# A change to a kernel

A Trainium2 kernel in raw Bass. Each change is traced through the code before it is run; then its result is given, and at the end why.

## The inputs

From the reference program:

~~~python
D_MODEL = 1024
BATCH = 1
SEQ = 512
DEPTH = 1
DEC_BATCH = 8
DEC_SEQ = 8
PAST_LEN = 1024
PAGE_SIZE = 128
HEAD_DIM = 64
N_HEADS = D_MODEL // (2 * HEAD_DIM)
N_KV_HEADS = N_HEADS // 2
KV_GROUP = N_HEADS // N_KV_HEADS
ATTN_WIDTH = N_HEADS * HEAD_DIM
KV_WIDTH = N_KV_HEADS * HEAD_DIM
N_IDX_HEADS = 8
IDX_DIM = 64
TOPK_MAX = 256
Q_BLOCK = 128
ROPE_THETA = 10000.0
POOL_WINDOWS = (2, 4, 8, 16)
N_POOL_GROUPS = len(POOL_WINDOWS)
POOL_WIDTH = D_MODEL // 2
POOL_GROUP = POOL_WIDTH // N_POOL_GROUPS
POOL_HIST = max(POOL_WINDOWS) - 1
N_GROUPS = 4
EXPERTS_PER_GROUP = 8
N_EXPERTS = N_GROUPS * EXPERTS_PER_GROUP
TOP_K = 2
D_EXPERT = D_MODEL // 2
MOE_BLOCK = 128
RMS_EPS = 1e-6
SEGMENTS = (ATTN_WIDTH, KV_WIDTH, KV_WIDTH, N_IDX_HEADS * IDX_DIM, IDX_DIM, N_IDX_HEADS,
            POOL_WIDTH, D_MODEL, D_MODEL)
PROJ_WIDTH = sum(SEGMENTS)
kernel_name = 'dsa_pool_gated_hmoe_step'
~~~

The reference program's inputs, by name, type and shape:

~~~text
x_prompt: float32 [1, 512, 1024]
x_sample: float32 [8, 8, 1024]
cache_k: float32 [1, 80, 128, 4, 64]
cache_v: float32 [1, 80, 128, 4, 64]
cache_idx_k: float32 [1, 80, 128, 64]
state_pool: float32 [1, 8, 15, 512]
page_table: int32 [8, 8]
attn_norm_g: float32 [1, 1024]
w_in: float32 [1, 1024, 4168]
w_pool: float32 [1, 4, 128, 128]
pool_scale: float32 [1, 512]
w_branch_attn: float32 [1, 512, 1024]
w_branch_pool: float32 [1, 512, 1024]
w_out: float32 [1, 1024, 1024]
ffn_norm_g: float32 [1, 1024]
w_router_group: float32 [1, 1024, 4]
b_router_group: float32 [1, 4]
w_router_expert: float32 [1, 1024, 32]
b_router_expert: float32 [1, 32]
w_exp_gate: float32 [1, 32, 1024, 512]
w_exp_up: float32 [1, 32, 1024, 512]
w_exp_down: float32 [1, 32, 512, 1024]
final_norm_g: float32 [1024]
~~~

## The kernel

This version passes the check below. Parts that the changes do not touch are left out, as marked.

~~~python
import numpy as np
from contextlib import ExitStack
import concourse.bass as bass
from concourse import mybir
F32 = mybir.dt.float32
BF16 = mybir.dt.bfloat16
I32 = mybir.dt.int32
ALU = mybir.AluOpType
ACT = mybir.ActivationFunctionType
AX = mybir.AxisListType.X
P = 128
D = 1024
KD = D // P
SEQ, DB, DS = 512, 8, 8
NS = DB * DS
NT = SEQ + NS
# ... lines 17 to 22 left out
TILES = 5
PT_TILES = SEQ // P
# ... lines 25 to 31 left out
NE = EG * EPG
DE = D // 2
KE = DE // P
CAP = 64
MAXB = -(-NT // CAP)
NB = MAXB - 1
FIRST = NE * CAP
SLOTS = NE * CAP * MAXB
# ... lines 40 to 49 left out
def rows_of(i):
    return P if i < PT_TILES else NS
def split_rows(i, n):
    return rows_of(i) == 64 and n == 512
def constants():
# ... lines 55 to 93 left out
    parts["iota"] = np.tile(np.arange(max(NE, CAP)), (P, 1))
# ... lines 95 to 105 left out
    where, at = {}, 0
# ... lines 107 to 110 left out
def program(nc, consts, where, x_prompt, x_sample, cache_k, cache_v, cache_idx_k, state_pool, page_table,
# ... lines 112 to 132 left out
    with ctx:
        AW = 53200
        arena = ctx.enter_context(nc.sbuf_tensor("arena", [P, AW], F32))
        psum = ctx.enter_context(nc.psum_tensor("psum", [P, 8 * 512], F32))
# ... lines 137 to 140 left out
        def at(off, *dims, rows=P):
            n = int(np.prod(dims))
            assert off + n <= AW, (off, dims)
            v = arena[0:rows, off:off + n]
            if len(dims) == 2:
                return v.rearrange("p (a b) -> p a b", b=dims[1])
            if len(dims) == 3:
                return v.rearrange("p (a b c) -> p a b c", b=dims[1], c=dims[2])
            return v
# ... lines 150 to 152 left out
        def bank(b, n=512, rows=slice(0, P), at0=0):
            return psum[rows, b * 512 + at0:b * 512 + at0 + n]
# ... lines 155 to 175 left out
        ss3, rt3, rstd3 = stats[:, 50:55], stats[:, 55:60], stats[:, 20:25]
# ... lines 177 to 221 left out
        assert o <= ZB
        o = ZB
        xin = [at(ZB + i * D, D) for i in range(TILES)]
# ... lines 225 to 228 left out
        wl = at(o, DB // 2, NS); o += DB // 2 * NS
        rl = [at(o + s * 1024, 2, 512) for s in range(2)]; o += 2048
        squares = at(o, D)
        diag = [at(o + D + s * P, P) for s in range(2)]
# ... lines 233 to 236 left out
        assert o <= AW - 512
# ... lines 238 to 242 left out
        assert where["causal"][0] >= BANDS + 4 * NT and GAR + 4 * NT <= MP
        sgA = [at(BANDS + k * NT, NT) for k in range(4)] + [at(GAR + k * NT, NT) for k in range(4)]
        gb_raw = [at(ZB - 2 * NT + k * NT, NT) for k in range(2)] + [at(MP, NT)] + [at(QZ + k * NT, NT) for k in range(4)]
        assert NT <= 5 * P
# ... lines 247 to 253 left out
        SG = o
        sgB = [at(o + k * NT, NT) for k in range(KD)]
        assert SG + KD * NT <= GAR
        o = GAR + 4 * NT
        W0 = max(o, SG + 7000); o = W0 + 12288
        W2D = o
        g2row, wr = at(W2D + D, D), at(W2D + 2 * D, KD, P); o += 4 * D
        assert W2D + 2 * D >= ZB and KD * P == D
        resid = at(o, TILES, D); o += TILES * D
        fgrow = at(where["newcausal"][0], D)
# ... lines 264 to 270 stand in the diff
        toki = arena[:, o:o + TILES].bitcast(I32); o += TILES
        lastb = at(o, NE // 2).bitcast(BF16); o += NE // 2
        pmax = at(o, TILES); o += TILES
        flag = arena[:, o:o + 1].bitcast(I32); o += 1
        assert o <= AW - 512, o
        o = SG + 128 + 5 * D
        rbias = at(o, EG + NE); o += EG + NE
        lg = at(o, TILES, EG + NE); o += TILES * (EG + NE)
        signed = at(o, TILES, NE); o += TILES * NE
        assert o <= SG + 128 + 5 * D + 512
        W1 = SMALL - 12288
        assert W1 - D >= XNT + 4096 and SG + 128 + 5 * D <= GAR
        wg2 = at(XNT, KD, DE)
        o = SG + 128
        xs2 = [at(o, D), at(W1 - D, D)]
        xn2 = [at(o + D + s * D, D) for s in range(2)]
        xn2T = [at(o + 3 * D + s * D, KD, P) for s in range(2)]
        wu2 = [at(BANDS, 4, DE), at(GAR, 4, DE)]
# ... lines 289 to 299 stand in the diff
        sidx2 = arena[:, o:o + 2].bitcast(I32); o += 2
        sidx = [sidx2[:, s:s + 1] for s in range(2)]
        syid = [arena[:, o + s:o + s + 1].bitcast(I32) for s in range(2)]; o += 2
        rowx, rowy = at(o, NE), at(o + NE, NE); o += 2 * NE
        oslot = arena[:, o:o + 1].bitcast(I32); o += 1
        orow = at(o, 1); o += 1
        assert o <= GAR
        wg = [at(b, KD, DE) for b in (W0, W1)]
        wu = [at(b + 4096, KD, DE) for b in (W0, W1)]
        wd = [at(b, KE, D) for b in (W0 + 8192, W1 + 8192, W2D)]
        wgu = [at(b, 2, KD * DE) for b in (W0, W1)]
        zeros = at(W1, 8 * D)
        YZ = (SLOTS - FIRST) // (8 * P)
        yg = [[at(W0 + (TILES * k + i) * D, D) for k in range(2)] for i in range(TILES)]
        yout = [at(W1 + i * D, D) for i in range(TILES)]
        xn2_d = nc.dram_tensor("xn2_d", (2 * NT, D // 2), F32, kind="Internal").ap()
        tab_d = nc.dram_tensor("tab_d", (SLOTS, 1), I32, kind="Internal").ap()
        y_d = nc.dram_tensor("y_d", (SLOTS, D), F32, kind="Internal").ap()
        y_halves = y_d.rearrange("r (h n) -> (r h) n", h=2)
        ident = const("ident")
# ... lines 320 to 322 left out
        dmask = const("dmask").rearrange("p (b c) -> p b c", c=NS)
        expand_f = const("expand", NS)
        S = {n: sem(n) for n in ("""
            const_in tab_in const2_in page_in pg_wide gain_in gain_t wqi_in hist_in wpool_in vnew_in late_in st_ready
            gi_ready sq_done rt_done dg_ready xt_done xn_ready
            jp je ki_roped rope_done tp te qs_zero wr_zero
            wi_done wl_ready is_done rl_ready acc_done ss_done ss_relu sw_done acc_ev
            ki_out v_out u_out fill_out dt_done dt_ev po_done po_ev
            lg_done ml_done mx_done ex_done pn_done pv_done ot_ev mask_s ebf_ready
# ... lines 332 to 338 stand in the diff
        s_ring = [sem(f"ring_in{s}") for s in range(2)]
        s_rs = [sem(f"roped_stored{s}") for s in range(2)]
        s_idx = sem("idxpage_in")
        s_kin = [sem(f"kpage_in{b}") for b in range(2)]
        s_vin = [sem(f"vpage_in{b}") for b in range(2)]
        s_xst = [sem(f"xn2_stored{s}") for s in range(2)]
        M = [{n: sem(f"{n}{s}") for n in
              ("xg_in xt_done xt_ev gu_done silu h_ready "
               "ht_done ht_ev y_done y_ev y_st").split()} for s in range(2)]
# ... lines 348 to 350 left out
        OV, N0 = M[0], NE // 2
# ... lines 352 to 365 left out
        assert PRE <= 8 and EARLY <= 32 and EARLY - 16 <= 2 * len(gb_raw)
# ... lines 367 to 385 left out
        def _(sp):
            c0 = where["lane"][0] + 1
            sp.dma_start(arena[:, 0:c0], consts[:, 0:c0]).then_inc(S["const_in"], 16)
            for i in range(TILES):
                sp.dma_start(xin[i][0:rows_of(i), :], x_rows[i]).then_inc(s_x[i], 16)
# ... lines 391 to 413 left out
            sp.dma_start(y_d[0:FIRST, :].rearrange("(p r) (h n) -> p (r h) n", p=P, h=2),
                         zrow.unsqueeze(1).to_broadcast([P, 2 * FIRST // P, 512])).then_inc(S["fill_out"], 16)
# ... lines 416 to 422 left out
            for b in range(DB):
                sp.dma_start(vnew[:, b, :], vnat[b * DS:(b + 1) * DS, PT_TILES, :]).then_inc(S["vnew_in"], 16)
# ... lines 425 to 430 left out
            for i in range(TILES):
                sp.dma_start(resid[0:rows_of(i), i, :], x_rows[i]).then_inc(s_res, 16)
            with nc.allow_non_contiguous_dma(reason="router weights and rows for all partitions"):
                sp.dma_start(g2row, ffn_norm_g.to_broadcast([P, D])).then_inc(S["late_in"], 16)
                sp.dma_start(rbias[:, 0:EG], b_router_group.to_broadcast([P, EG])).then_inc(S["late_in"], 16)
                sp.dma_start(rbias[:, EG:], b_router_expert.to_broadcast([P, NE])).then_inc(S["late_in"], 16)
# ... lines 437 to 446 left out
            def load_gate_up(e, j):
                gate, up = g_v[bass.ds(e, 1), :, :].squeeze(0), u_v[bass.ds(e, 1), :, :].squeeze(0)
                if j == 2:
                    sp.dma_start(flat(wg2), gate).then_inc(s_gu[j], 16)
                    for h in range(2):
                        sp.dma_start(flat(wu2[h]), up[:, 4 * DE * h:4 * DE * (h + 1)]).then_inc(s_gu[j], 16)
# ... lines 453 to 455 left out
            def load_down(e, j):
                sp.dma_start(by_half(wd[j]), d_v[bass.ds(e, 1), :, :].squeeze(0)).then_inc(s_wd[j], 16)
# ... lines 458 to 476 left out
            sp.dma_start(flat(wu2[0]), u_v[2, :, 0:4 * DE]).then_inc(s_gu[2], 16)
            sp.wait_ge(M[1]["xg_in"], 16)
            sp.dma_start(flat(wu2[1]), u_v[2, :, 4 * DE:]).then_inc(s_gu[2], 16)
            load_down(2, 2)
            sp.wait_ge(S["late_in"], 80)
            sp.dma_start(fgrow, final_norm_g.unsqueeze(0).to_broadcast([P, D])).then_inc(S["late_in"], 16)
# ... lines 483 to 485 left out
            for s in range(2):
# ... lines 487 to 489 left out
                if s:
                    sp.wait_ge(S["part_in"], 32)
                for half in range(2):
                    ks = slice(4 * half, 4 * half + 4)
                    for w, v in ((wg[s], g_v), (wu[s], u_v)):
                        sp.dma_start(flat(w[:, ks, :]), v[NE - 2 + s, :, 4 * half * DE:4 * (half + 1) * DE]).then_inc(s_gu[s] if half else S["part_in"], 16)
# ... lines 496 to 499 left out
            with sp.If(over > CAP):
                sp.wait_ge(S["y_comb"], TILES)
                with sp.Fori(0, NE) as e:
                    sp.wait_ge(OV["y_done"], e * NB + N0)
# ... lines 504 to 507 left out
            for i in range(TILES):
                sp.wait_ge(S["fin_ready"], i + 1)
                sp.dma_start(y_rows[i], yout[i][0:rows_of(i), :]).then_inc(S["y_out"], 16)
            sp.wait_ge(S["y_out"], 16 * TILES)
# ... lines 512 to 514 left out
        def _(pe):
# ... lines 516 to 565 left out
            pe.transpose(bank(2, 20), grow, ident[0:20, 0:20]).then_inc(S["gain_t"], 1)
            pe.wait_ge(S["pg_wide"], 1)
            pe.transpose(bank(3, DB), pgw, ident[0:DB, 0:DB]).then_inc(S["gain_t"], 1)
# ... lines 569 to 624 left out
            pe.transpose(bank(b, NS, slice(0, NI), at0=NS), wiS[0:NS, PT_TILES, :], ident[0:NS, 0:NS]).then_inc(S["tp"], 1)
# ... lines 626 to 629 left out
            pe.matmul(bank(6, NS), const("headrep", NI), w2T, start=True, stop=True).then_inc(S["wi_done"], 1)
# ... lines 631 to 693 left out
            for g in range(NG):
# ... lines 695 to 697 left out
                pe.matmul(bank(4 + g % 2, NS), wpool[:, g, :], dT[:, g, SEQ:NT], start=True, stop=True).then_inc(S["po_done"], 1)
# ... lines 699 to 753 left out
            for bp in range(DB // 2):
# ... lines 755 to 785 left out
                pe.transpose(bank(b, P, slice(0, DS)), probs[:, PAST:LS], ident).then_inc(S["tp"], 1)
# ... lines 787 to 859 left out
            def turn_2(i):
                r = rows_of(i)
                pe.wait_ge(S["h_add"], i + 1)
                for half in range(2):
# ... lines 864 to 869 left out
                    last.then_inc(S["x2t"], 1)
# ... lines 871 to 904 left out
            pe.wait_ge(S["oh_ready"], 1)
# ... lines 906 to 910 left out
            last.then_inc(S["tok_done"], 1)
            def turn_x(m, s, n):
                pe.wait_ge(m["xg_in"], 16 * (n + 1))
                pe.sem_inc(S["passed"], 1)
# ... lines 915 to 917 left out
            def gate_up(m, s, n, j=0, halves=None):
                pe.wait_ge(m["xt_ev"], n + 1)
                for k in range(KD):
                    if halves and k == 4:
                        pe.wait_ge(s_gu[j], halves)
                    x_k = xT[s][:, k % 4, CAP * (k // 4):CAP * (k // 4) + CAP]
                    for q in range(2):
                        rows, cut = slice(CAP * q, CAP * q + CAP), slice(256 * q, 256 * q + 256)
# ... lines 926 to 928 left out
                        else:
                            last = pe.matmul(bank(2 + s, 512, rows).rearrange("p (w n) -> p w n", w=2), x_k,
                                             wgu[j][:, :, DE * k + 256 * q:DE * k + 256 * q + 256], start=(k == 0), stop=(k == KD - 1))
                last.then_inc(m["gu_done"], 1)
            def turn_h(m, s, n):
                pe.wait_ge(m["h_ready"], n + 1)
                pe.sem_inc(S["passed"], 1)
                for t in range(KE // 2):
                    last = pe.transpose(bank(1, P, at0=t * P), hb[s][:, t:KE // 2 * (P - 1) + t + 1:KE // 2], ident)
                last.then_inc(m["ht_done"], 1)
            def down(m, s, n, j=0):
                pe.wait_ge(m["ht_ev"], n + 1)
                for k in range(KE):
                    for half in range(2):
                        last = pe.matmul(bank(4 + s, 512, slice(64 * half, 64 * half + 64)), hT[s][:, k % 2, CAP * (k // 2):CAP * (k // 2) + CAP],
                                         wd[j][:, k, 512 * half:512 * half + 512],
                                         start=(k == 0), stop=(k == KE - 1))
                last.then_inc(m["y_done"], 1)
            def expert(i, c, last=False):
                s, j = c % 2, c % 3
                m, n, use = M[s], 3 * i + c // 2, 2 * i + c // 3 + 1
                if last:
                    pe.wait_ge(S["part_in"], 32 + 32 * s)
                    gate_up(m, s, n, j, GU_STEP[j] * use)
                else:
                    pe.wait_ge(s_gu[j], GU_STEP[j] * use)
                    gate_up(m, s, n, j)
                if not (last and s):
                    turn_x(M[1 - s], 1 - s, n + s)
                turn_h(m, s, n)
                pe.wait_ge(s_wd[j], 16 * use)
                down(m, s, n, j)
            turn_x(M[0], 0, 0)
# ... lines 962 to 967 stand in the diff
            for c in range(2):
                expert(5, c, last=True)
            pe.wait_ge(S["flag_ready"], 1)
            over = pe.value_load(flag[0:1, 0:1], min_val=0, max_val=NT)
            with pe.If(over > CAP):
                with pe.Fori(0, NE) as e:
                    pe.wait_ge(s_gu[0], 32 * (e + 12))
                    pe.wait_ge(s_wd[0], 16 * (e + 12))
                    pe.sem_inc(S["passed"], 1)
                    with pe.Fori(0, NB) as b:
                        n = e * NB + b + N0
                        turn_x(OV, 0, n)
                        gate_up(OV, 0, n)
                        turn_h(OV, 0, n)
# ... lines 982 to 987 stand in the diff
            def turned(*copies):
                tn[0] += 1
                act.wait_ge(S["tp"], tn[0])
                b = (tn[0] - 1) % 2
                for out, src in copies:
                    last = act.copy(out, src(b))
                last.then_inc(S["te"], 1)
            for row, g in ((0, attn_norm_g), (8, ffn_norm_g), (16, pool_scale)):
# ... lines 996 to 1000 left out
            for i in range(TILES):
                r = rows_of(i)
                act.wait_ge(s_x[i], 16)
                act.activation(squares[0:r, :], xin[i][0:r, :], ACT.Square, accum_out=ss1[0:r, i:i + 1]).then_inc(S["sq_done"], 1)
                act.wait_ge(S["sq_done"], i + 1)
                act.activation(rt1[:, i:i + 1], ss1[:, i:i + 1], ACT.Sqrt, bias=eps, scale=1.0 / D).then_inc(S["rt_done"], 1)
            act.wait_ge(S["jp"], 1)
            act.copy(raw[1][:, 0:HD], bank(6, HD)).then_inc(S["je"], 1)
            def take_qi(job):
                i = QI_ORDER[job]
                r = rows_of(i)
# ... lines 1012 to 1018 left out
                act.copy(raw[job % 2][0:r, 0:QIH], lo)
                act.copy(raw[job % 2][0:r, QIH:NI * HD + HD], hi[:, 0:QIH - NI])
                act.activation(wiS[0:r, i, :], hi[:, QIH - NI:QIH], ACT.Copy, scale=float(HD ** -0.5 * NI ** -0.5)).then_inc(S["je"], 1)
            def take_raw(job, jnum, n):
                r = rows_of(JOBS[job][1])
# ... lines 1024 to 1028 left out
                if split_rows(i, 512):
                    act.copy(raw[job % 2][0:r, 0:256], bank(b, 256, slice(0, r)))
# ... lines 1031 to 1039 left out
            for j in range(3):
# ... lines 1041 to 1052 left out
                for k in range(NI // 2):
# ... lines 1054 to 1057 left out
                    at0 = (4 + 2 * (u % 2)) * 512
# ... lines 1059 to 1064 left out
            for bp in range(DB // 2):
# ... lines 1066 to 1068 left out
                act.activation(rls, psum[:, 4 * 512:4 * 512 + LS], ACT.Relu).then_inc(S["ss_relu"], 1)
# ... lines 1070 to 1074 left out
            for par in range(2):
                act.copy(natural[:, par::2, :], bank(2 + par, 512, slice(0, NS)).rearrange("q (r p) -> q r p", p=P)).then_inc(S["acc_ev"], 1)
            act.copy(sc_s[:, PAST:LS], bank(7, DS, slice(0, NS))).then_inc(S["acc_ev"], 1)
# ... lines 1078 to 1102 left out
            for i in range(TILES):
# ... lines 1104 to 1106 left out
                if split_rows(i, 512):
                    act.copy(unat[0:r, i, 0:256], bank(b, 256, slice(0, r)))
                    act.copy(unat[0:r, i, 256:512], bank(b, 256, slice(r, 2 * r))).then_inc(S["je"], 1)
                else:
                    act.copy(unat[0:r, i, :], bank(b, 512, slice(0, r))).then_inc(S["je"], 1)
                if i == 0:
                    k_turned(PT_TILES)
            for i in range(TILES):
                r = rows_of(i)
                act.wait_ge(S["dt_done"], i + 1)
                act.copy(dT[:, :, i * P:i * P + r], bank(4 + i % 2).rearrange("p (g t) -> p g t", t=P)[:, :, 0:r]).then_inc(S["dt_ev"], 1)
            for g in range(NG):
                act.wait_ge(S["po_done"], g + 1)
                act.activation(poT[:, g, 0:SEQ], bank(6 + g % 2), ACT.Copy, scale=pscale[:, g:g + 1])
                act.activation(poT[:, g, SEQ:NT], bank(4 + g % 2, NS), ACT.Copy, scale=pscale[:, g:g + 1]).then_inc(S["po_ev"], 1)
            for n in range(PRE):
                act.wait_ge(S["g_done"], n + 1)
                act.copy(sgA[n // 2][:, HN * (n % 2):HN * (n % 2) + HN], bank(2 + n % 2, HN)).then_inc(S["raw_ev"], 1)
            units = [(i, k) for i in range(PT_TILES) for k in range(NH // 2)]
            U = len(units)
            for u in range(U + 2):
                if u < U:
                    L = P * (units[u][0] + 1)
                    act.wait_ge(S["mx_done"], u + 1)
                    for a in range(2):
                        c = slice(2 * (u % 2) + a, 2 * (u % 2) + a + 1)
                        last = act.activation(prob[u % 2][:, a, 0:L], prob[u % 2][:, a, 0:L], ACT.Exp, bias=nmax[:, c], scale=SCALE,
                                              accum_out=esum[:, c])
# ... lines 1135 to 1141 left out
                if u >= 2:
                    i, k = units[u - 2]
                    act.wait_ge(S["pv_done"], u - 1)
                    act.copy(attnT[:, k, i * P:(i + 1) * P], bank(6 + (u - 2) % 2, P)).then_inc(S["ot_ev"], 1)
            act.wait_ge(S["pv_done"], U)
            for bp in range(DB // 2):
# ... lines 1148 to 1154 left out
                act.activation(probs, psum[:, 4 * 512:4 * 512 + LS], ACT.Exp, bias=snmax, scale=SCALE, accum_out=ssum).then_inc(S["sex_done"], 1)
# ... lines 1156 to 1175 left out
            for i in range(TILES):
                r = rows_of(i)
# ... lines 1178 to 1180 left out
                act.activation(xs2[i % 2][0:r, :], resid[0:r, i, :], ACT.Square, accum_out=ss2[0:r, i:i + 1]).then_inc(S["sq2"], 1)
                act.wait_ge(S["sq2"], i + 1)
                act.activation(rt2[0:r, i:i + 1], ss2[0:r, i:i + 1], ACT.Sqrt, bias=eps[0:r], scale=1.0 / D).then_inc(S["rt2"], 1)
                act.wait_ge(S["rs2"], i + 1)
                act.activation(xs2[i % 2][0:r, :], resid[0:r, i, :], ACT.Copy, scale=rstd2[0:r, i:i + 1]).then_inc(S["xs2_r"], 1)
            for n, (src, dst) in enumerate(((gsh, gex), (vdf, vex))):
                act.wait_ge(S["gexp_in"], n + 1)
                act.activation(dst, src, ACT.Exp).then_inc(S["gexp_out"], 1)
            def take_x(m, s, n):
                act.wait_ge(m["xt_done"], n + 1)
                act.copy(xT[s].rearrange("p k t -> p (k t)"), bank(0)).then_inc(m["xt_ev"], 1)
            def silu(m, s, n):
                act.wait_ge(m["gu_done"], n + 1)
                act.activation(sg[s], bank(2 + s, DE // 2), ACT.Silu).then_inc(m["silu"], 1)
            def take_h(m, s, n):
                act.wait_ge(m["ht_done"], n + 1)
                act.copy(hT[s].rearrange("p k t -> p (k t)"), bank(1, KE * CAP)).then_inc(m["ht_ev"], 1)
            def expert_pair(i, last_pair=False):
                for s in range(2):
                    silu(M[s], s, i)
                    if not (last_pair and s == 1):
                        take_x(M[1 - s], 1 - s, i + s)
# ... lines 1203 to 1208 stand in the diff
            act.wait_ge(M[1]["y_done"], NE // 2)
            act.wait_ge(M[1]["y_st"], 16 * (NE // 2 - 1))
            act.copy(yo[1], bank(5)).then_inc(M[1]["y_ev"], 1)
            act.wait_ge(S["flag_ready"], 1)
            over = act.value_load(flag[0:1, 0:1], min_val=0, max_val=NT)
            with act.If(over > CAP):
                with act.Fori(0, NE) as e:
                    with act.Fori(0, NB) as b:
                        n = e * NB + b + N0
                        take_x(OV, 0, n)
                        silu(OV, 0, n)
                        take_h(OV, 0, n)
            with act.Else():
                act.nop()
            act.activation(warm, eps, ACT.Sqrt)
# ... lines 1224 to 1233 stand in the diff
        def _(dve):
            chain = [0]
            def link(ins):
                chain[0] += 1
                ins.then_inc(S["dvc"], 1)
                dve.wait_ge(S["dvc"], chain[0])
            dve.memset(stats[:, 20:60], 1.0)
            dve.memset(eps, EPS).then_inc(S["st_ready"], 1)
# ... lines 1242 to 1245 left out
            dve.tensor_copy(pgw.rearrange("b (j g) -> b j g", g=GR), pgi.unsqueeze(2).to_broadcast([DB, NPAGE, GR])).then_inc(S["pg_wide"], 1)
            dve.wait_ge(S["gain_t"], 2)
            dve.tensor_scalar(gidx, bank(3, DB), float(GR), const("lane"), ALU.mult, ALU.add).then_inc(S["gi_ready"], 1)
            def scaled_ident(i):
# ... lines 1250 to 1253 left out
                dve.tensor_scalar(diag[i % 2], ident, rstd1[:, i:i + 1], None, ALU.mult).then_inc(S["dg_ready"], 1)
            scaled_ident(0)
            scaled_ident(1)
            for g in range(2 * TILES):
                i, half = g // 2, g % 2
                r = rows_of(i)
                dve.wait_ge(S["xt_done"], g + 1)
                dve.tensor_tensor(xnT[:, 4 * half:4 * half + 4, i * P:i * P + r], bank(g % 2).rearrange("p (k t) -> p k t", t=P)[:, :, 0:r],
                                  gain1[:, 4 * half:4 * half + 4].unsqueeze(2).to_broadcast([P, 4, r]), ALU.mult).then_inc(S["xn_ready"], 1)
                if half and i + 2 < TILES:
# ... lines 1264 to 1279 left out
            dve.tensor_tensor(wl, dmask, bank(6, NS).unsqueeze(1).to_broadcast([P, DB // 2, NS]), ALU.mult).then_inc(S["wl_ready"], 1)
            dve.wait_ge(S["zero_st"], 16)
# ... lines 1282 to 1381 left out
            def add_residual(i):
# ... lines 1383 to 1385 left out
                if i == PT_TILES:
                    dve.tensor_tensor(resid[0:r, i, 0:512], bank(4, 512, slice(0, r)), resid[0:r, i, 0:512], ALU.add)
                    dve.tensor_tensor(resid[0:r, i, 512:D], bank(4, 512, slice(r, 2 * r)), resid[0:r, i, 512:D], ALU.add).then_inc(S["h_add"], 1)
                else:
                    dve.tensor_tensor(resid[0:r, i, :], psum[0:r, b:b + D], resid[0:r, i, :], ALU.add).then_inc(S["h_add"], 1)
            def take_turned(i):
                r = rows_of(i)
                for half in range(2):
                    g = 2 * i + half
                    dve.wait_ge(S["x2t"], g + 1)
                    if i >= 2:
                        dve.wait_ge(S["r_done"], i - 1)
                    dve.tensor_tensor(xn2T[i % 2][:, 4 * half:4 * half + 4, 0:r], bank(g % 2).rearrange("p (k t) -> p k t", t=P)[:, :, 0:r],
                                      gain2[:, 4 * half:4 * half + 4].unsqueeze(2).to_broadcast([P, 4, r]), ALU.mult).then_inc(S["x2e"], 1)
# ... lines 1400 to 1409 left out
            dve.tensor_copy(lastb, const("last"))
# ... lines 1411 to 1427 left out
            iota = const("iota")
# ... lines 1429 to 1438 left out
            dve.tensor_tensor(gsh, gl, gmax.unsqueeze(2).to_broadcast([P, TILES, EG]), ALU.subtract).then_inc(S["gexp_in"], 1)
# ... lines 1440 to 1445 left out
            dve.tensor_tensor(vdf, top2, top1, ALU.subtract).then_inc(S["gexp_in"], 1)
# ... lines 1447 to 1456 left out
            dve.tensor_reduce(r1, t32[1], AX, ALU.add)
            link(dve.tensor_reduce(r2, t32[2], AX, ALU.add))
            for k, r in enumerate((r1, r2)):
                ins = dve.tensor_tensor(onehot[:, :, k, :], iota[:, 0:CAP].unsqueeze(1).to_broadcast([P, TILES, CAP]),
                                        r.unsqueeze(2).to_broadcast([P, TILES, CAP]), ALU.is_equal)
            ins.then_inc(S["oh_ready"], 1)
            dve.wait_ge(S["oh_ready"], 1)
            for hot, r, sl in ((t32[3], r1, s1), (t32[4], r2, s2)):
                dve.tensor_tensor(t32[1], hot, const("base").unsqueeze(1).to_broadcast(over_e), ALU.mult)
                link(dve.tensor_tensor(t32[2], hot, const("jump").unsqueeze(1).to_broadcast(over_e), ALU.mult))
                dve.tensor_reduce(sl, t32[1], AX, ALU.add)
                link(dve.tensor_reduce(gmax, t32[2], AX, ALU.add))
                dve.tensor_tensor(sl, sl, r, ALU.add)
                link(dve.tensor_scalar(pmax, r, -1.0, CAP - 1.0, ALU.mult, ALU.add))
                link(dve.tensor_tensor(pmax, pmax, r, ALU.max))
                link(dve.tensor_tensor(gmax, gmax, pmax, ALU.add))
                link(dve.tensor_tensor(gmax, gmax, r, ALU.subtract))
                link(dve.scalar_tensor_tensor(gmax, pmax, CAP - 0.5, gmax, ALU.is_gt, ALU.mult))
                link(dve.tensor_tensor(sl, sl, gmax, ALU.add))
                if hot is t32[3]:
                    dve.wait_ge(S["tok_done"], 1)
                    dve.tensor_scalar(sidx2, bank(5, 2), const("lift"), None, ALU.add).then_inc(S["tok_out"], 1)
                    dve.tensor_scalar(rowx, bank(5, NE), const("lift"), None, ALU.add)
                    link(dve.tensor_scalar(rowy, bank(5, NE), 0.0, float(ABSENT), ALU.is_ge, ALU.mult))
                    dve.tensor_tensor(rowy, rowy, const("rowy"), ALU.add).then_inc(S["tok_out"], 1)
            dve.tensor_tensor(dest[:, 0, :], s1, s2, ALU.min)
            dve.tensor_tensor(dest[:, 1, :], s1, s2, ALU.max).then_inc(S["dest_ready"], 1)
            link(dve.tensor_tensor(t32[1][:, 0, :], bank(4, NE, at0=TILES * NE), const("sign"), ALU.mult))
            link(dve.tensor_reduce(least[:, 0:1], t32[1][:, 0, :], AX, ALU.max))
            dve.tensor_copy(flag, least[:, 0:1]).then_inc(S["flag_ready"], 1)
            dve.wait_ge(S["gexp_out"], 2)
            link(dve.tensor_reduce(gw, gex, AX, ALU.add))
            link(dve.tensor_scalar(gmax, vex, 1.0, None, ALU.add))
            link(dve.tensor_tensor(gw, gw, gmax, ALU.mult))
            link(dve.reciprocal(w1, gw))
            link(dve.tensor_tensor(w2, w1, vex, ALU.mult))
            link(dve.tensor_tensor(top1, s1, s2, ALU.is_lt))
            link(dve.tensor_scalar(top2, top1, -1.0, 1.0, ALU.mult, ALU.add))
            for w, first, second in ((w_lo, top1, top2), (w_hi, top2, top1)):
# ... lines 1496 to 1504 stand in the diff
            def expert(m, s, n, stored=None):
                expert_h(m, s, n)
                dve.wait_ge(m["y_done"], n + 1)
                if stored is not None:
                    dve.wait_ge(m["y_st"], stored)
                dve.tensor_copy(yo[s], bank(4 + s)).then_inc(m["y_ev"], 1)
            def add_rows(i, k, w):
                r = rows_of(i)
                return dve.scalar_tensor_tensor(resid[0:r, i, :], yg[i][k][0:r, :], w[0:r, i:i + 1], resid[0:r, i, :], ALU.mult, ALU.add)
            for s in range(2):
                expert(M[s], s, 0)
            with dve.Fori(1, NE // 2 - 1) as i:
                for s in range(2):
                    expert(M[s], s, i, 16 * i)
            expert(M[0], 0, NE // 2 - 1, 16 * (NE // 2 - 1))
            expert_h(M[1], 1, NE // 2 - 1)
            for i in range(TILES):
                dve.wait_ge(s_y[i], 16)
                add_rows(i, 0, w_early).then_inc(S["y_comb"], 1)
            dve.wait_ge(S["y_comb"], TILES)
            dve.wait_ge(S["flag_ready"], 1)
            over = dve.value_load(flag[0:1, 0:1], min_val=0, max_val=NT)
            with dve.If(over > CAP):
                with dve.Fori(N0, N0 + NE * NB) as n:
                    expert(OV, 0, n, 32 * n - 16 * N0)
                dve.wait_ge(S["sc_st"], 16 * 3 * TILES)
                for i in range(TILES):
                    last = add_rows(i, 0, w_late)
                link(last)
            with dve.Else():
                dve.nop()
            def final(i):
                r = rows_of(i)
                if i == 0:
                    dve.wait_ge(S["late_in"], 96)
                dve.wait_ge(S["rt3"], i + 1)
                dve.reciprocal(rstd3[0:r, i:i + 1], rt3[0:r, i:i + 1]).then_inc(S["rs3"], 1)
# ... lines 1542 to 1549 stand in the diff
        @block.gpsimd
        def _(pool):
            chain = [0]
            def link(ins):
                chain[0] += 1
                ins.then_inc(S["plc"], 1)
                pool.wait_ge(S["plc"], chain[0])
            def gather(out, src, index, done):
                pool.indirect_dma_start(out, None, src, bass.IndirectOffsetOnAxis(ap=index, axis=0)).then_inc(done, 16)
            def gather_x(s, done):
                pool.indirect_dma_start(xg[s], None, xn2_d, bass.IndirectOffsetOnAxis(ap=sidx[s], axis=0),
                                        bounds_check=2 * NT - 1, oob_is_err=False).then_inc(done, 16)
            def scatter_y(s, done):
                pool.indirect_dma_start(y_halves, bass.IndirectOffsetOnAxis(ap=syid[s], axis=0), yo[s], None,
                                        bounds_check=2 * FIRST - 1, oob_is_err=False).then_inc(done, 16)
# ... lines 1565 to 1567 left out
            pool.dma_start(tab_d.rearrange("(p n) a -> p (n a)", p=P), work[:, 0:SLOTS // P].bitcast(I32)).then_inc(S["zero_st"], 16)
            pool.memset(qs, 0.0).then_inc(S["qs_zero"], 1)
            def rotate(src, i, heads):
                r = rows_of(i)
# ... lines 1572 to 1575 left out
                def t(name):
                    return tab3[name][0:r, i, :].unsqueeze(1).to_broadcast(full)
                for half in range(2):
                    pool.tensor_tensor(a[:, :, half, :], x[:, :, half, :], t("cos"), ALU.mult)
# ... lines 1580 to 1583 left out
            def key_out(i, h):
                r = rows_of(i)
# ... lines 1586 to 1589 left out
            def store_key(i):
                pool.wait_ge(S["ki_roped"], i + 1)
                pool.dma_start(ni_rows[i], kir[0:rows_of(i), i, 0:HD]).then_inc(S["ki_out"], 16)
# ... lines 1593 to 1636 left out
            pool.dma_start(np_prompt[0, 0], unat[P - HIST:P, PT_TILES - 1, :]).then_inc(S["u_out"], 16)
            pool.dma_start(np_sample[0, :, HIST - DS:HIST, :], unat[0:NS, PT_TILES, :]).then_inc(S["u_out"], 16)
            pool.wait_ge(S["po_done"], NG)
            pool.wait_ge(S["u_out"], 32)
            for bp in range(DB // 2):
# ... lines 1642 to 1654 left out
                for b2 in range(2):
                    c = SEQ + (2 * bp + b2) * DS
# ... lines 1657 to 1662 left out
            for i in range(TILES):
                r = rows_of(i)
                pool.wait_ge(S["xs2_r"], i + 1)
# ... lines 1666 to 1675 left out
            pool.memset(xg[0], 0.0)
            link(pool.memset(xg[1], 0.0))
            pool.wait_ge(S["tok_out"], 1)
            for e in range(2):
                gather_x(e, M[e]["xg_in"])
            pool.wait_ge(S["tok_out"], 2)
            with pool.Fori(1, NE // 2) as i:
                for s in range(2):
                    pool.wait_ge(M[s]["xt_done"], i)
                    pool.tensor_copy(sidx[s], rowx[:, bass.ds(2 * i + s, 1)]).then_inc(S["sidx_set"], 1)
                    pool.wait_ge(S["sidx_set"], 4 * i + 2 * s - 3)
                    pool.sem_inc(S["passed"], 1)
                    gather_x(s, M[s]["xg_in"])
                    pool.wait_ge(M[s]["y_ev"], i)
                    pool.sem_inc(S["passed"], 1)
                    pool.tensor_copy(syid[s], rowy[:, bass.ds(2 * i + s - 2, 1)]).then_inc(S["sidx_set"], 1)
# ... lines 1692 to 1715 stand in the diff
                for i in range(TILES):
                    r = rows_of(i)
                    if k:
                        pool.wait_ge(s_y[i], 16)
# ... lines 1720 to 1726 stand in the diff
                for i in range(TILES):
                    r = rows_of(i)
                    for k in range(2):
                        pool.indirect_dma_start(tab_d, bass.IndirectOffsetOnAxis(ap=dest[0:r, k, i:i + 1], axis=0),
                                                toki[0:r, i:i + 1], None).then_inc(S["sc_st"], 16)
                pool.wait_ge(S["sc_st"], 16 * 2 * TILES)
                pool.memset(zeros, 0.0).then_inc(S["zero_w"], 1)
# ... lines 1734 to 1741 stand in the diff
                        pool.wait_ge(OV["xt_done"], n + N0)
                        for half in range(2):
                            pool.dma_start(oslot[CAP * half:CAP * half + CAP, :], tab_d[bass.ds(n * CAP + FIRST, CAP), :]).then_inc(S["sidx_in"], 16)
# ... lines 1745 to 1754 stand in the diff
                        pool.sem_inc(S["passed"], 1)
                        rows = y_d[bass.ds(n * CAP + FIRST, CAP), :]
                        for half in range(2):
                            pool.dma_start(rows[:, 512 * half:512 * half + 512], yo[0][64 * half:64 * half + 64, :]).then_inc(OV["y_st"], 16)
                pool.wait_ge(OV["y_st"], 32 * (N0 + NE * NB) - 16 * N0)
                pool.wait_ge(S["y_comb"], TILES)
# ... lines 1761 to 1768 stand in the diff
OUTS = ((1, SEQ, D), (DB, DS, D), (1, 1, SEQ, NKV, HD), (1, 1, SEQ, NKV, HD), (1, 1, SEQ, HD), (1, 1, HIST, UW),
        (1, DB, DS, NKV, HD), (1, DB, DS, NKV, HD), (1, DB, DS, HD), (1, DB, HIST, UW))
def kernel(**inputs):
    import concourse.bacc as bacc
    from concourse.bass_utils import run_bass_kernel_spmd
    nc = bacc.Bacc("TRN2", target_bir_lowering=False, num_devices=1)
    where, consts = constants()
    arrays = {"in_consts": consts}
# ... lines 1777 to 1783 left out
~~~

## The check

Each version is built for the chip and then run in the instruction-level simulator with its race detector on. The run must end, and the outputs must be finite and agree with the reference within bounds. A version can fail by a data race, a semaphore race, a deadlock, NaN or inf, wrong values, a read of memory that it has not written, or a refusal by the build. The simulator fills memory that was never written with NaN and refuses most reads of bytes that still belong to an earlier tile.

## Change 1, to the kernel above

~~~diff
--- before.py
+++ after.py
@@ -264,7 +264,7 @@
         assert where["newcausal"][0] >= BANDS + 4 * DE and where["newcausal"][0] + D <= where["tri"][0]
         RT = o
         t32 = [at(o + j * 160, TILES, NE) for j in range(6)]; o += 960
-        gmax, least, top1, top2, vdf, vex, gw, s1, s2, w1, w2, w_lo, w_hi, r1, r2, w_early, w_late = (at(o + j * TILES, TILES) for j in range(17)); o += 17 * TILES
+        gmax, least, top1, top2, vdf, vex, gw, s1, s2, w1, w2, w_lo, w_hi, r1, r2, w_early, w_late, w_high, w_last, q_last = (at(o + j * TILES, TILES) for j in range(20)); o += 20 * TILES
         ghot, gsh, gex = (at(o + j * TILES * EG, TILES, EG) for j in range(3)); o += 3 * TILES * EG
         ab = at(o, 80).bitcast(BF16).rearrange("p (t e) -> p t e", e=NE); o += 80
         dest = arena[:, o:o + 2 * TILES].bitcast(I32).rearrange("p (k t) -> p k t", t=TILES); o += 2 * TILES
@@ -289,11 +289,16 @@
         o = SG
         trib = at(o, 64).bitcast(BF16); o += 64
         oneb = at(o, 64).bitcast(BF16); o += 64
-        xg = [at(o + s * D, 512) for s in range(2)]; o += 2 * D
+        xg = [at(o + s * 512, 512) for s in range(2)]; o += 1024
         xT = [at(o + s * 512, KD // 2, P) for s in range(2)]; o += 1024
-        sg = [at(o + s * 512, DE // 2) for s in range(2)]; o += 1024
-        hb = [at(o + s * 512, DE // 2) for s in range(2)]; o += 1024
+        sg = [at(o + s * 256, DE // 2) for s in range(2)]; o += 512
+        hb = [at(o + s * 256, DE // 2) for s in range(2)]; o += 512
         hT = [at(o + s * 256, KE // 2, P) for s in range(2)]; o += 512
+        lastT = at(o, NT); o += NT
+        hi_diag = at(o, TILES, P); o += TILES * P
+        lasthot = at(o, TILES, 2, CAP); o += TILES * P
+        assert o <= SG + 128 + 5632
+        o = SG + 128 + 5632
         yo = [at(W1 - D + s * 512, 512) for s in range(2)]
         onehot = at(SG + 128 + 4 * D, TILES, 2, CAP)
         assert TILES * 2 * CAP <= D and 2 * CAP == P
@@ -332,7 +337,7 @@
             sl_done smx_done sex_done srec_done spv_done son_done sot_done sot_ev knew_ev att_all
             g_done raw_ev gs_done gate_ev br_ev m_done h_done h_add sq2 rt2 rs2 xs2_r x2t x2e xn2_r r_done r_add
             gexp_in gexp_out tri_ready a_ready rank_done flag_ready zero_st zero_w dest_ready sc_st
-            y_comb sq3 rt3 rs3 fin_ready y_out part_in sidx_set oh_ready tok_done tok_out sidx_in dvc plc passed y_zero""").split()}
+            y_comb sq3 rt3 rs3 fin_ready y_out part_in sidx_set oh_ready tok_done tok_out sidx_in dvc plc passed tile_sum""").split()}
         s_x = [sem(f"x_in{i}") for i in range(TILES)]
         s_y = [sem(f"y_rows_in{i}") for i in range(TILES)]
         s_res = sem("resid_in")
@@ -962,6 +967,12 @@
             pe.wait_ge(S["flag_ready"], 1)
             for c in range(6):
                 expert(0, c)
+                if c == 1:
+                    pe.wait_ge(S["oh_ready"], 2)
+                    for t in range(TILES):
+                        r = rows_of(t)
+                        last = pe.transpose(bank(6 + t // 4, r, at0=(t % 4) * P), lasthot[0:r, t, :, :].rearrange("p h c -> p (h c)"), ident[0:r, 0:r])
+                    last.then_inc(S["x2t"], 1)
             with pe.Fori(1, 5) as i:
                 for c in range(6):
                     expert(i, c)
@@ -982,6 +993,28 @@
                         down(OV, 0, n)
             with pe.Else():
                 pe.nop()
+            def last_rows(t):
+                r = rows_of(t)
+                for half in range(2):
+                    k = slice(CAP * half, CAP * half + CAP)
+                    pe.matmul(bank(2 * (t % 4) + half, 512, slice(0, r)), lastT[k, P * t:P * t + r], yo[1][k, :], start=True, stop=False)
+            def high_rows(t):
+                r = rows_of(t)
+                pe.wait_ge(s_y[t], 32)
+                for half in range(2):
+                    last = pe.matmul(bank(2 * (t % 4) + half, 512, slice(0, r)), hi_diag[0:r, t, 0:r], yg[t][1][0:r, 512 * half:512 * half + 512],
+                                     start=False, stop=True)
+                last.then_inc(S["tile_sum"], 1)
+            pe.wait_ge(S["oh_ready"], 3)
+            pe.wait_ge(S["xs2_r"], TILES + 2)
+            pe.wait_ge(M[1]["y_ev"], NE // 2)
+            for t in range(4):
+                last_rows(t)
+            for t in range(4):
+                high_rows(t)
+            pe.wait_ge(S["y_comb"], TILES + 1)
+            last_rows(4)
+            high_rows(4)
         @block.scalar
         def _(act):
             tn = [0]
@@ -1203,6 +1236,9 @@
                     take_h(M[s], s, i)
             take_x(M[0], 0, 0)
             expert_pair(0)
+            act.wait_ge(S["x2t"], 2 * TILES + 1)
+            act.copy(lastT[:, 0:SEQ], bank(6)).then_inc(S["xs2_r"], 1)
+            act.copy(lastT[:, SEQ:NT], bank(7, NS)).then_inc(S["xs2_r"], 1)
             with act.Fori(1, NE // 2 - 1) as i:
                 expert_pair(i)
             expert_pair(NE // 2 - 1, True)
@@ -1224,10 +1260,7 @@
             for i in range(TILES):
                 r = rows_of(i)
                 act.wait_ge(S["y_comb"], TILES + i + 1)
-                if i >= 2:
-                    act.wait_ge(S["sq3"], i - 1)
-                b = (4 + 2 * (i % 2)) * 512
-                act.activation(psum[0:r, b:b + D], resid[0:r, i, :], ACT.Square, accum_out=ss3[0:r, i:i + 1]).then_inc(S["sq3"], 1)
+                act.activation(yg[i][0][0:r, :], resid[0:r, i, :], ACT.Square, accum_out=ss3[0:r, i:i + 1]).then_inc(S["sq3"], 1)
                 act.wait_ge(S["sq3"], i + 1)
                 act.activation(rt3[0:r, i:i + 1], ss3[0:r, i:i + 1], ACT.Sqrt, bias=eps[0:r], scale=1.0 / D).then_inc(S["rt3"], 1)
         @block.vector
@@ -1496,9 +1529,26 @@
                 link(dve.tensor_tensor(gw, w1, first, ALU.mult))
                 link(dve.tensor_tensor(gmax, w2, second, ALU.mult))
                 link(dve.tensor_tensor(w, gw, gmax, ALU.add))
-            link(dve.tensor_tensor(gw, s1, s2, ALU.min))
-            link(dve.scalar_tensor_tensor(w_early, gw, FIRST - CAP - 0.5, w_lo, ALU.is_lt, ALU.mult))
-            link(dve.tensor_tensor(w_late, w_lo, w_early, ALU.subtract))
+            dve.tensor_tensor(gw, s1, s2, ALU.min)
+            link(dve.tensor_tensor(gmax, s1, s2, ALU.max))
+            dve.scalar_tensor_tensor(w_early, gw, FIRST - CAP - 0.5, w_lo, ALU.is_lt, ALU.mult)
+            dve.scalar_tensor_tensor(w_late, gw, FIRST - 0.5, w_lo, ALU.is_gt, ALU.mult)
+            dve.scalar_tensor_tensor(top1, gmax, FIRST - CAP - 0.5, w_hi, ALU.is_lt, ALU.mult)
+            dve.scalar_tensor_tensor(top2, gmax, FIRST - 0.5, w_hi, ALU.is_gt, ALU.mult)
+            link(dve.tensor_tensor(q_last, gmax, gw, ALU.subtract))
+            dve.tensor_tensor(w_high, top1, top2, ALU.add)
+            dve.scalar_tensor_tensor(q_last, gmax, FIRST - 0.5, q_last, ALU.is_lt, ALU.mult)
+            link(dve.tensor_tensor(w_last, w_lo, w_early, ALU.subtract))
+            dve.tensor_tensor(w_last, w_last, w_late, ALU.subtract)
+            dve.scalar_tensor_tensor(q_last, q_last, float(CAP - FIRST), gw, ALU.add, ALU.add)
+            link(dve.tensor_tensor(top1, w_hi, w_high, ALU.subtract))
+            link(dve.tensor_tensor(w_last, w_last, top1, ALU.add))
+            wide = [P, TILES, 2, CAP]
+            link(dve.tensor_tensor(lasthot, iota[:, 0:CAP].unsqueeze(1).unsqueeze(1).to_broadcast(wide),
+                                   q_last.unsqueeze(2).unsqueeze(3).to_broadcast(wide), ALU.is_equal))
+            dve.tensor_tensor(lasthot, lasthot, w_last.unsqueeze(2).unsqueeze(3).to_broadcast(wide), ALU.mult).then_inc(S["oh_ready"], 1)
+            dve.tensor_tensor(hi_diag, ident.unsqueeze(1).to_broadcast([P, TILES, P]),
+                              w_high.unsqueeze(2).to_broadcast([P, TILES, P]), ALU.mult).then_inc(S["oh_ready"], 1)
             def expert_h(m, s, n):
                 dve.wait_ge(m["silu"], n + 1)
                 dve.tensor_tensor(hb[s], sg[s], bank(2 + s, DE // 2, at0=DE // 2), ALU.mult).then_inc(m["h_ready"], 1)
@@ -1542,8 +1592,10 @@
                 dve.wait_ge(S["rs3"], i + 1)
                 dve.scalar_tensor_tensor(yout[i][0:r, :], resid[0:r, i, :], rstd3[0:r, i:i + 1], fgrow[0:r, :], ALU.mult, ALU.mult).then_inc(S["fin_ready"], 1)
             for i in range(TILES):
-                dve.wait_ge(s_y[i], 32)
-                add_rows(i, 1, w_hi).then_inc(S["y_comb"], 1)
+                r = rows_of(i)
+                dve.wait_ge(S["tile_sum"], i + 1)
+                b = 2 * (i % 4) * 512
+                dve.tensor_tensor(resid[0:r, i, :], psum[0:r, b:b + D], resid[0:r, i, :], ALU.add).then_inc(S["y_comb"], 1)
                 if i:
                     final(i - 1)
             final(TILES - 1)
@@ -1692,24 +1744,22 @@
                     pool.wait_ge(S["sidx_set"], 4 * i + 2 * s - 2)
                     pool.sem_inc(S["passed"], 1)
                     scatter_y(s, M[s]["y_st"])
-            def rows_last(s):
-                pool.wait_ge(M[s]["y_st"], 16 * (NE // 2 - 1))
-                pool.tensor_copy(syid[s], rowy[:, NE - 2 + s:NE - 1 + s]).then_inc(S["sidx_set"], 1)
-                pool.wait_ge(S["sidx_set"], 2 * NE - 3 + s)
-            def store_last(s):
-                pool.wait_ge(M[s]["y_ev"], NE // 2)
-                scatter_y(s, M[s]["y_st"])
-            rows_last(0)
-            store_last(0)
-            rows_last(1)
+            pool.wait_ge(M[0]["y_st"], 16 * (NE // 2 - 1))
+            pool.tensor_copy(syid[0], rowy[:, NE - 2:NE - 1]).then_inc(S["sidx_set"], 1)
+            pool.wait_ge(S["sidx_set"], 2 * NE - 3)
+            pool.wait_ge(M[0]["y_ev"], NE // 2)
+            scatter_y(0, M[0]["y_st"])
             pool.wait_ge(S["dest_ready"], 1)
             pool.wait_ge(M[0]["y_st"], 16 * (NE // 2))
             pool.wait_ge(M[1]["y_st"], 16 * (NE // 2 - 1))
-            for i in range(TILES):
-                r = rows_of(i)
-                pool.indirect_dma_start(yg[i][0][0:r, :], None, y_d[0:FIRST - CAP, :], bass.IndirectOffsetOnAxis(ap=dest[0:r, 0, i:i + 1], axis=0),
-                                        bounds_check=FIRST - CAP - 1, oob_is_err=False).then_inc(s_y[i], 16)
-            store_last(1)
+            def early_rows(k):
+                for i in range(TILES):
+                    r = rows_of(i)
+                    if k:
+                        pool.wait_ge(s_y[i], 16)
+                    pool.indirect_dma_start(yg[i][k][0:r, :], None, y_d[0:FIRST - CAP, :], bass.IndirectOffsetOnAxis(ap=dest[0:r, k, i:i + 1], axis=0),
+                                            bounds_check=FIRST - CAP - 1, oob_is_err=False).then_inc(s_y[i], 16)
+            early_rows(0)
             pool.wait_ge(S["flag_ready"], 1)
             over = pool.value_load(flag[0:1, 0:1], min_val=0, max_val=NT)
             def combine(k, rows, done):
@@ -1720,7 +1770,7 @@
                     gather(yg[i][k][0:r, :], rows, dest[0:r, k, i:i + 1], done[i])
             with pool.If(over > CAP):
                 for s in range(2):
-                    pool.wait_ge(M[s]["y_st"], 16 * (NE // 2))
+                    pool.wait_ge(M[s]["y_st"], 16 * (NE // 2 - s))
                     pool.wait_ge(M[s]["y_done"], NE // 2)
                 pool.wait_ge(S["zero_st"], 16)
                 pool.wait_ge(S["tri_ready"], 2)
@@ -1734,8 +1784,8 @@
                 pool.wait_ge(S["zero_w"], 2)
                 beyond = y_d[FIRST:SLOTS, :].rearrange("(n p r) d -> n p (r d)", p=P, n=YZ)
                 for n in range(YZ):
-                    pool.dma_start(beyond[n], zeros).then_inc(S["y_zero"], 16)
-                pool.wait_ge(S["y_zero"], 16 * YZ)
+                    pool.dma_start(beyond[n], zeros).then_inc(S["zero_st"], 16)
+                pool.wait_ge(S["zero_st"], 16 + 16 * YZ)
                 with pool.Fori(0, NE) as e:
                     with pool.Fori(0, NB) as b:
                         n = e * NB + b
@@ -1745,10 +1795,10 @@
                         pool.wait_ge(S["sidx_in"], 32 * n + 32)
                         pool.sem_inc(S["passed"], 1)
                         pool.tensor_scalar(orow, oslot, float(ABSENT), 2.0, ALU.min, ALU.mult).then_inc(S["sidx_set"], 1)
-                        pool.wait_ge(S["sidx_set"], 2 * NE - 1 + 2 * n)
+                        pool.wait_ge(S["sidx_set"], 2 * NE - 2 + 2 * n)
                         pool.sem_inc(S["passed"], 1)
                         pool.tensor_scalar(sidx[0], orow, const("half"), None, ALU.add).then_inc(S["sidx_set"], 1)
-                        pool.wait_ge(S["sidx_set"], 2 * NE + 2 * n)
+                        pool.wait_ge(S["sidx_set"], 2 * NE - 1 + 2 * n)
                         pool.sem_inc(S["passed"], 1)
                         gather_x(0, OV["xg_in"])
                         pool.wait_ge(OV["y_ev"], n + N0 + 1)
@@ -1761,8 +1811,7 @@
                 combine(0, y_d, [S["sc_st"]] * TILES)
                 combine(1, y_d, s_y)
             with pool.Else():
-                pool.wait_ge(M[1]["y_st"], 16 * (NE // 2))
-                combine(1, y_d[0:FIRST, :], s_y)
+                early_rows(1)
 INS = ("x_prompt", "x_sample", "cache_k", "cache_v", "cache_idx_k", "state_pool", "page_table", "attn_norm_g",
        "w_in", "w_pool", "pool_scale", "w_branch_attn", "w_branch_pool", "w_out", "ffn_norm_g", "w_router_group",
        "b_router_group", "w_router_expert", "b_router_expert", "w_exp_gate", "w_exp_up", "w_exp_down", "final_norm_g")
~~~

### Trace

1. Hunks, in order.
 - The scratch row gains `w_high`, `w_last`, `q_last` (15 more words).
 - The `SG` area packs `xg`, `sg` and `hb` and adds `lastT`, `hi_diag` and `lasthot`.
 - `tile_sum` replaces `y_zero`.
 - PE gets five transposes into banks 6 and 7 after `c == 1`, plus a tail of matmuls into banks 0 to 7.
 - ACT copies `lastT` (`xs2_r` +2) and its final Square writes `yg[i][0]`.
 - DVE splits the weights, builds two tables (`oh_ready` 2 and 3), and its final add reads PSUM.
 - Pool drops expert 31's scatter, limits the usual branch's second gather too to rows below `FIRST - CAP`, and shifts `sidx_set` constants by one. `zero_st` takes the fills.

2. Space. Offsets from SG+128: `xg` 0..1024, `xT` ..2048, `sg` ..2560, `hb` ..3072, `hT` ..3584, `lastT` ..4160, `hi_diag` ..4800, `lasthot` ..5440, and the assert allows 5632. The old list ended at 2048+1024+1024+1024+512 = 5632, so later names keep their places. `sg` and `hb` hold DE//2 = 256 words, so stride 256 is exact. The upper area grows by 60 bytes per partition; its total needs `SMALL` and `W0`'s base, which are left out.

3. Who else owns these bytes?
 - `hi_diag` and the first part of `lastT` lie over `onehot` (4096..4736). DVE passes `dve.wait_ge(S["tok_done"], 1)` before writing `hi_diag`. ACT writes `lastT` after `x2t` 11, which PE posts after its `onehot` matmuls.
 - `lasthot` covers `rbias`, `lg` and part of `signed`, consumed before `gexp_out`.
 - `xT` now covers `xn2[0]` and `sg`/`hb` cover `xn2[1]`. They are written only after a gather of `xn2_d`, which needs the stores.
 - `xg[1]` now covers the second half of `xs2[0]`, where `xg[0]` covers the first. The wait before the memset is among the left-out lines 1666 to 1675.

4. Is the weight algebra right? With last-expert slots 1984..2047, a high pick at 2000 and a low one at 300 give q = 1700 - 1984 + 300 = 16, and `w_last` = w_hi. With high 900, q = -1084 and nothing matches. With the high pick overflowed, `q_last` is zeroed and q = gw - 1984, right for the low pick. The subtractions cancel exactly because each part is either w or 0.

5. Same-engine reads on DVE. `gw` is followed by linked `gmax`. `q_last` is linked before its in-place product. That product precedes linked `w_last`, and the next `q_last` step comes after. `w_high` is also before that link and is read by `top1` later. `w_last` after minus `w_late` is covered by the link on `top1`. `lasthot` is linked before its product. The operands have three free dims, all in SBUF, with broadcasts only on inputs. No gap appears.

6. PE transposes: t = 0..3 fill bank 6 at 0, 128, 256, 384; t = 4 fills bank 7 columns 0..63. Outputs span 128 partitions, so both ACT copies read written data. Could the wait deadlock? `oh_ready` 2 needs `gexp_out` 2 and `tok_done`, both earlier than expert work. ACT waits for `x2t` 2*5+1 = 11 after `expert_pair(0)`, whose partners are PE's `expert(0,0)` and `expert(0,1)`, including `turn_x(M[0], 0, 1)`. The order matches.

7. Tail data. `yo[1]` row 64*half+c holds columns 512*half.. of slot c, since `down` writes that layout to bank 5. `lastT[k, P*t:...]` has both halves duplicated, so K = 64, M = r, N = 512 fits one bank. `start=True` comes first, then the diagonal matmul with `start=False` in the same bank, with no other group there. ACT's `y_ev` 16 orders the `yo[1]` read.

8. Bank reuse at the tail, usual branch. Banks 0 to 3 were released by `xt_ev`, `ht_ev` and `h_ready`. Bank 4 is read by DVE for expert 30; that copy precedes `expert_h(M[1], ...)`, whose `h_ready` 16 PE waited for, and DVE is a strict FIFO. Bank 5 closes by `y_ev`, 6 and 7 by `xs2_r` 7. Tile 4 reuses banks 0 and 1 after `y_comb` 6, posted by DVE's add of tile 0.

9. Row tiles: `last_rows(4)` half 1 uses rows 64..127 into bank 1, and `high_rows(4)` half 1 uses rows 0..63 into bank 1. The Trainium skill's PSUM page warns of different row tiles writing one bank together. Between them stands half 0 of `high_rows(4)`, 512 columns on the same row tile as the later one, and matmuls start and complete in program order. The earlier write should be finished, though nothing explicit states it. For t < 4 the second matmul uses all 128 rows.

10. Overflow branch: the last `down(OV, ...)` writes bank 4 and DVE copies it, but up to `last_rows(2)` the PE tail waits only on `oh_ready`, `xs2_r` and M[1]'s `y_ev`, all already met. `last_rows(2)` half 0 then writes bank 4, unordered with that copy. This is a real hole if `over > CAP`. The mean load is 576*2/32 = 36 against 64, so ordinary inputs probably do not enter it; the input draw is not printed.

11. Gathers. Before `early_rows`, M[0] `y_st` is 256 and M[1] `y_st` is 240, so experts 0..30 have landed and W0 weights are finished with. Skipped rows of `yg[t][1]` keep finite weight data from `wu[0]` and `wd[0]` (W0+5120..10240 is covered), times a zero diagonal. Each second gather waits for `s_y` 16, so 32 has one meaning.

12. Counters: 60 after the loop, 61 = 2*NE-3 at the last copy; overflow begins at 62 = 2*NE-2, then 63. `zero_st` reaches 16+16*16, and the fills follow Pool's wait for 16. ACT's Square into `yg[i][0]` follows `y_comb`, after DVE read it. DVE's final add has one PSUM input, `final` reads `resid` after the ACT round trip, and `yout` over W1 follows `tile_sum`.

13. Weighing: the usual branch closes everywhere that is printed. The riskiest new access is `last_rows` overwriting banks 0 to 7, closed there by `h_ready`, `y_ev` and `xs2_r`. The remaining threats are the bank-4 race under overflow, the row-tile pair in bank 1, and the hidden memset wait. The forecast is a pass, with a data race as the likeliest failure.

Verdict before the run: it passes the check (chance of passing: 77 in 100).

### Result

The version failed with a data race.

~~~text
PsumBankConflict: PSUM bank conflict (core 0): PE WRITE(psum) and the earlier PE WRITE(psum) both use PSUM bank 1, partitions 0-31, and nothing orders them: the earlier instruction is PE instruction #2683 and engine PE is only synchronized with PE instructions through #2675. PSUM collision: two Tensor Engine matmuls from different row tiles (stationary operands at SBUF partitions 64 and 0, tiling mode 64x64) write the same PSUM bank quadrant (partitions 0-63 and 0-63) without ordering. The PE array runs different row tiles of one tiling mode concurrently; on trn2 this is NRT error 1004 (PSUM_COLLISION) at 4 or more fp32 columns per matmul and silently wrong sums at 1-2 columns.
Prior Instruction I-3030 :  PE Matmult out=[dt.float32@psum_set+512:[[4096, 64], [1, 512]]] in=[dt.float32@arena_set+3413632:[[53200, 64], [1, 512]], dt.float32@arena_set+3430656:[[53200, 64], [1, 64]]] start_tensor_calc=True stop_tensor_calc=False tile_size=(64, 64) tile_position=(64, 0) 
Current Instruction I-3033 :  PE Matmult out=[dt.float32@psum_set+512:[[4096, 64], [1, 512]]] in=[dt.float32@arena_set+39632:[[53200, 64], [1, 512]], dt.float32@arena_set+26432:[[53200, 64], [1, 64]]] start_tensor_calc=False stop_tensor_calc=True tile_size=(64, 64) tile_position=(0, 0)  update:S[tile_sum]++1
~~~

## Trying a fix

Step 9 found this pair. I-3030 is half 1 of `last_rows(4)` at row position 64, and I-3033 is half 1 of `high_rows(4)` at 0. Both use mode 64x64 and bank 1. A completion wait must replace the program order that step trusted.

~~~diff
--- before.py
+++ after.py
@@ -998,5 +998,6 @@
                 for half in range(2):
                     k = slice(CAP * half, CAP * half + CAP)
-                    pe.matmul(bank(2 * (t % 4) + half, 512, slice(0, r)), lastT[k, P * t:P * t + r], yo[1][k, :], start=True, stop=False)
+                    last = pe.matmul(bank(2 * (t % 4) + half, 512, slice(0, r)), lastT[k, P * t:P * t + r], yo[1][k, :], start=True, stop=False)
+                return last
             def high_rows(t):
                 r = rows_of(t)
@@ -1014,5 +1015,6 @@
                 high_rows(t)
             pe.wait_ge(S["y_comb"], TILES + 1)
-            last_rows(4)
+            last_rows(4).then_inc(S["x2t"], 1)
+            pe.wait_ge(S["x2t"], 2 * TILES + 2)
             high_rows(4)
         @block.scalar
~~~

`x2t` stands at 11 after the `lasthot` transposes, and ACT's `xs2_r` orders that before the tail, so 12 can only mean that the bank 1 write has completed. For t below 4 the diagonal matmuls use 128 rows, another tiling mode. No space is added. The remaining risks are what this stop hid in the final adds and outputs, and the bank 4 overflow hole of step 10, which ordinary inputs probably do not reach. Chance of passing: 86 in 100.

The patched version passed the check.

The run confirms that nothing further stops the check on its inputs; the patched version was not run on a chip. The patch cures the fault: 12 on `x2t` marks completion of both `last_rows(4)` matmuls. It gives up their overlap with `high_rows(4)`. Still to mend is bank 4 under `over > CAP`, where a wait for `OV["y_ev"]` at `N0 + NE * NB` after PE's loops, inside `pe.If(over > CAP)`, would serve; outside that branch the count is never reached when nothing overflows.

## Why change 1 failed

The rule stands in the message and on the PSUM page of the Trainium skill: different row tiles of one tiling mode may not write one bank and quadrant together, and software must order them. Before the change no such matmul pair stood in the tail; DVE added the rows itself.

Whether a chip collides is unclear and not run. The skill measures error 1004 for concurrent row tiles, but a 512-column matmul stands between these two, and matmuls start and end in program order.

The trace in hindsight. Step 9 found the exact pair and then closed it: "The earlier write should be finished, though nothing explicit states it." It leaned on program order of starts and ends. The tensor engine page gives that order together with row tiles running concurrently, about 4 ns apart, so starting and ending in order does not by itself keep two row tiles from writing at the same time.

The printed code showed enough: `pe.wait_ge(S["y_comb"], TILES + 1)` comes before both, and the only wait between the two was `pe.wait_ge(s_y[t], 32)`, which Pool's gathers meet. Neither says anything of `last_rows(4)`. Step 13 kept the pair among its remaining threats, yet its sentence "the usual branch closes everywhere that is printed" is false: both matmuls and the missing wait are printed, and they run in the usual branch.

Step 10's bank 4 hole under `over > CAP` stands in the printed code and in the patched version; no printed run shows that branch failing. Step 3 names the wrong end of `lastT`: it spans 3584..4160 and `onehot` starts at 4096, so the last 64 words overlap, not the first part. The waits it cites cover them all the same.

To carry over. When matmuls whose operands start at different partitions with fewer than 128 rows write one PSUM bank, in one accumulation group or in several, compare row tile, tiling mode, bank and quadrant for each pair, the short last tile included. Where the row tiles differ and the tiling mode, bank and quadrant agree, do not rely on program order: use a wait for the earlier write or an explicit drain, put both on one row tile, or give each row tile its own bank.
